# A change to a kernel

A Trainium2 kernel in raw Bass for eight cores. Each change is traced through the code before it is run; then its result is given, and at the end why.

## The inputs

From the reference program:

~~~python
D_MODEL = 2048
BATCH = 16
SEQ = 2048
DEPTH = 1
HEAD_DIM = 128
ATTN_PATTERNS = ((128, 1), (512, 4), (2048, 16))
N_GROUPS = len(ATTN_PATTERNS)
HEADS_PER_GROUP = 4
ATTN_QKV = N_GROUPS * HEADS_PER_GROUP * HEAD_DIM
ATTN_OUT = HEADS_PER_GROUP * HEAD_DIM
BLK = 128
CONV_WIDTH = 1024
CONV_K = 3
MEM_LEN = 256
MEM_HEADS = 4
MEM_HEAD_DIM = 256
MEM_W = MEM_HEADS * MEM_HEAD_DIM
N_BRANCH = 3
EPS = 1e-6
SPLIT_SIZES = (ATTN_QKV, ATTN_QKV, ATTN_QKV, ATTN_OUT,
               CONV_WIDTH, CONV_WIDTH, CONV_WIDTH, CONV_WIDTH,
               MEM_W, MEM_W, N_BRANCH * D_MODEL)
IN_COLS = int(sum(SPLIT_SIZES))
SPLIT_IDX = [int(i) for i in np.cumsum(SPLIT_SIZES)[:-1]]
kernel_name = "hybrid_dilated_attn_shortconv_memory_gated_merge"
def setup_inputs(seed: int = 0) -> dict:
    key = jax.random.key(seed)
    ks = jax.random.split(key, 16)
    f32 = jnp.float32
    def w(k, shape, fan_in):
        return jax.random.normal(k, shape, f32) * (fan_in ** -0.5)
    def gain(k, shape):
        return 1.0 + 0.02 * jax.random.normal(k, shape, f32)
    return {
        "x": jax.random.normal(ks[0], (BATCH, SEQ, D_MODEL), f32),
        "mem": jax.random.normal(ks[1], (BATCH, MEM_LEN, D_MODEL), f32),
        "norm_g": gain(ks[2], (D_MODEL,)),
        "mem_norm_g": gain(ks[3], (D_MODEL,)),
        "w_in": w(ks[4], (D_MODEL, IN_COLS), D_MODEL),
        "attn_q_norm": gain(ks[5], (N_GROUPS, HEAD_DIM)),
        "attn_k_norm": gain(ks[6], (N_GROUPS, HEAD_DIM)),
        "conv_w": w(ks[7], (CONV_K, CONV_WIDTH), CONV_K),
        "mem_w_kv": w(ks[8], (D_MODEL, 2 * MEM_W), D_MODEL),
        "mem_q_norm": gain(ks[9], (MEM_HEAD_DIM,)),
        "mem_k_norm": gain(ks[10], (MEM_HEAD_DIM,)),
        "w_br_attn": w(ks[11], (ATTN_OUT, D_MODEL), ATTN_OUT),
        "w_br_conv": w(ks[12], (CONV_WIDTH, D_MODEL), CONV_WIDTH),
        "w_br_mem": w(ks[13], (MEM_W, D_MODEL), MEM_W),
        "w_out": w(ks[14], (D_MODEL, D_MODEL), D_MODEL),
    }
~~~

## The kernel

This version passes the check below. Parts that the changes do not touch are left out, as marked.

~~~python
import contextlib
import numpy as np
import ml_dtypes
import concourse.bass as bass
import concourse.mybir as mybir
from concourse.bass_utils import run_bass_kernel_spmd
F32 = mybir.dt.float32
BF16 = mybir.dt.bfloat16
AF = mybir.ActivationFunctionType
ALU = mybir.AluOpType
S = 2048
D = 2048
NKC = 16
INC = 17408
EPS = 1e-6
NW = 6
DEPTH = NW - 1
C_Q, C_K, C_V, C_ZA = 0, 1536, 3072, 4608
C_CB, C_CC, C_CV, C_CZ = 5120, 6144, 7168, 8192
C_MQ, C_MZ, C_G = 9216, 10240, 11264
DIL = (1, 4, 16)
# ... lines 22 to 38 left out
        self.dry = dry
# ... lines 40 to 126 left out
def build(nseq=2, debug=False):
    nc = bass.Bass("TRN2", target_bir_lowering=False)
    def din(name, shape, dt=F32):
        return nc.dram_tensor(name, list(shape), dt, kind="ExternalInput").ap()
# ... lines 131 to 137 left out
    conv_w = din("conv_w", [3, 1024])
    mem_w_kv = din("mem_w_kv", [D, 2048])
    mem_q_norm = din("mem_q_norm", [256])
    mem_k_norm = din("mem_k_norm", [256])
    w_br_attn = din("w_br_attn", [512, D])
    w_br_conv = din("w_br_conv", [1024, D])
    w_br_mem = din("w_br_mem", [1024, D])
    w_out = din("w_out", [D, D])
# ... lines 146 to 151 stand in the diff
        dbg = nc.dram_tensor("dbg", [128, 36 * 2048], BF16, kind="ExternalOutput").ap()
    def dscr(name, nblk, nk):
        return nc.dram_tensor(name, [nblk, 128, nk, 128], BF16, kind="Internal").ap()
    ws = {
        "in": dscr("ws_in", 136, 16),
        "kv": dscr("ws_kv", 16, 16),
# ... lines 158 to 173 left out
    with es:
        def sb(name, shape, dt):
            return es.enter_context(nc.sbuf_tensor(name, list(shape), dt))
        hT = sb("hT", [128, 16, 2048], BF16)
        bo = sb("bo", [128, 20, 2048], BF16)
        Db = sb("Db", [128, 4, 2048], BF16)
        wp = sb("wp", [128, NW, 2048], BF16)
        tmp = sb("tmp", [128, 7, 512], F32)
        ub = sb("ub", [128, 2, 514], F32)
        ident = sb("ident", [128, 128], BF16)
# ... lines 184 to 189 stand in the diff
        gmq = sb("gmq", [128, 2], F32)
        gmk = sb("gmk", [128, 2], F32)
        cw = sb("cw", [128, 3, 8], F32)
        sml = sb("sml", [128, 16], F32)
        psb = [es.enter_context(nc.psum_tensor("ps%d" % i, [128, 512], F32)) for i in range(8)]
        def sem(name):
            return es.enter_context(nc.semaphore(name))
        eng_sems = {e: [sem("s_%s_%d" % (e, i)) for i in range(6)] for e in ("pe", "act", "dve", "pool")}
        eng_sems["sp"] = []
        ch_w = _Chan([sem("c_w%d" % i) for i in range(NW)])
# ... lines 200 to 205 left out
        def emit_all(P, plan):
            ps_idle = list(range(8))
            def ps_alloc():
                assert ps_idle, "all psum banks live"
                return ps_idle.pop(0)
            def ps_free(i):
                assert i not in ps_idle
                ps_idle.append(i)
            def PSB(i):
                return ("ps", i)
            def T(i):
                return tmp[:, i, :]
            def TB(i):
                return tmp[:, i, :].bitcast(BF16)
            def TK(i):
                return ("tmp", i)
            def BO(j, c=None):
                return ("bo", j) if c is None else ("bo", j, c)
            def mm(out, lhsT, rhs, start, stop, reads, writes):
                P.op("pe", lambda e: e.matmul(out, lhsT, rhs, start=start, stop=stop, skip_group_check=True),
                     reads, writes)
# ... lines 227 to 235 left out
            def tt(eng, out, in0, in1, op, reads, writes):
                P.op(eng, lambda e: e.tensor_tensor(out=out, in0=in0, in1=in1, op=op), reads, writes)
            def stt(out, in0, scalar, in1, op0, op1, reads, writes):
                P.op("dve", lambda e: e.scalar_tensor_tensor(out=out, in0=in0, scalar=scalar, in1=in1,
                                                             op0=op0, op1=op1), reads, writes)
            def ts(eng, out, in0, scalar1, op0, reads, writes):
                P.op(eng, lambda e: e.tensor_scalar(out=out, in0=in0, scalar1=scalar1, scalar2=None, op0=op0),
                     reads, writes)
            def cp(eng, out, in_, reads, writes):
                if eng == "act":
                    P.op("act", lambda e: e.activation(out=out, in_=in_, func=AF.Copy), reads, writes)
                else:
                    P.op(eng, lambda e: e.tensor_copy(out=out, in_=in_), reads, writes)
# ... lines 249 to 255 stand in the diff
            def w_issue(n):
                desc = plan[n]
                slot = n % NW
                off = 0
                for (name, j) in desc:
                    nk = wnk[name]
                    dst = wp[:, slot, off * 128:(off + nk) * 128]
# ... lines 263 to 266 left out
            def w_prefetch(limit):
                w_convert_upto(limit + CONV_AHEAD - NW)
                while wst["issued"] < min(len(plan), limit):
                    w_issue(wst["issued"])
                    wst["issued"] += 1
            def wget_group(descs, hold=0):
# ... lines 273 to 290 left out
            def wget(*desc):
                return wget_group([desc])[0]
            conv_done = set()
            def convert(name, j, gate):
# ... lines 295 to 297 left out
                dst = ws[name][j]
                src = wsrc[name][j // 4, j % 4] if name == "out" else wsrc[name][j]
                P.dma("pool", lambda e: e.dma_start(out=dst, in_=src), ch_cv, reads=gate, writes=[("ws", name, j)])
            def cdma(dst, src, key):
                P.dma("sp", lambda e: e.dma_start(out=dst, in_=src, allow_slow_non_contiguous=True), ch_c, writes=[key])
            def constants():
                with nc.allow_non_contiguous_dma(reason="tiny const loads"):
                    cdma(gq[:], attn_q_norm.rearrange("g e -> e g"), "gq")
# ... lines 306 to 311 stand in the diff
            if not P.dry:
                cdma(ident[:], c_ident, "ident")
                P.op("dve", lambda e: e.memset(ones[:], 1.0), writes=["ones"])
            def norm_transpose(tiles, xslots, eng, first):
                nx = len(xslots)
                xs = [bo[:, k:k + 2, :].rearrange("p a b -> p (a b)").bitcast(F32) for k in xslots]
                xk = [[BO(k), BO(k + 1)] for k in xslots]
                if first:
# ... lines 320 to 329 left out
                def gain(i):
# ... lines 331 to 345 left out
                def turned(i):
                    s = i % 2
                    dstT, col, dst_keys = tiles[i][2:5]
# ... lines 349 to 378 left out
            def HT(*cs):
                return [("hT", half, c) for half in range(2) for c in cs]
            def proj_fm(wv, wk, c):
                b_ = ps_alloc()
                for kc in range(NKC):
                    mm(psb[b_][:], wv[:, kc, :], hT[:, kc, c * 512:(c + 1) * 512], kc == 0, kc == NKC - 1,
                       [wk] + HT(c), [PSB(b_)])
                return b_
            def rms_a(banks, t_sq):
                sqv = TB(t_sq)
                for i, b_ in enumerate(banks):
                    act(sqv[:, i * 512:(i + 1) * 512], psb[b_][:], AF.Square, [], [PSB(b_), TK(t_sq)])
            def rms_b1(banks, t_sq):
                sqv = TB(t_sq)
                n = len(banks)
                sb_ = ps_alloc()
                for i in range(n):
# ... lines 396 to 407 stand in the diff
            def flush_pending():
                todo = pend[:]
                del pend[:]
# ... lines 411 to 417 stand in the diff
                rr["n"] += 1
                t_sq, t_r = (0, 1) if k == 0 else (5, 4)
# ... lines 420 to 426 stand in the diff
                act(T(t), psb[zb][:], AF.Exp, [], [PSB(zb), TK(t)], scale=-1.0)
                act(T(t), T(t), AF.Ln, [], [TK(t)], bias=1.0)
                act(T(t), T(t), AF.Exp, [], [TK(t)], scale=-1.0)
            ykeys = []
            MK = [("mT", k) for k in range(4)]
            MV = [("mT", k) for k in range(4, 8)]
            def memrows(si):
# ... lines 434 to 437 left out
            def norms(si, xslots, eng):
                mhT, MH = memrows(si)
                tiles = [(x[si, i * 128:(i + 1) * 128, :], norm_g, hT, i * 128, [[("hT", 0, i // 4)], [("hT", 1, i // 4)]])
                         for i in range(16)]
                tiles += [(mem[si, i * 128:(i + 1) * 128, :], mem_norm_g, mhT, i * 128, [MH, MH]) for i in range(2)]
                return norm_transpose(tiles, xslots, eng, si == 0)
            for si in range(nseq):
# ... lines 445 to 447 left out
                def mem_keys(mh):
                    banks = []
                    for e in range(2):
                        wv, wk = wget(("kv", mh * 2 + e))
                        b_ = ps_alloc()
# ... lines 453 to 457 left out
                    if not P.dry:
# ... lines 459 to 462 left out
                        sb_ = ps_alloc()
# ... lines 464 to 495 left out
                def convw(j):
                    return wget_group([[("in", (cb_ + j * 128) // 128)] for cb_ in (C_CZ, C_CB, C_CC, C_CV)])
                def conv_block(j, wts):
                    (wZ, kZ), (wB, kB), (wC, kC), (wV, kV) = wts
                    for c in range(4):
# ... lines 501 to 518 left out
                        tt("dve", u[:, 2:514], psb[bV][:], u[:, 2:514], ALU.mult, [], [PSB(bV), uk])
                        ps_free(bV)
                        if c < 3:
                            cp("pool", un[:, 0:2], u[:, 512:514], [uk], [unk])
                        ts("pool", T(2), u[:, 2:514], cw[:, 0, j:j + 1], ALU.mult, [uk, "cw"], [TK(2)])
                        stt(T(2), u[:, 1:513], cw[:, 1, j:j + 1], T(2), ALU.mult, ALU.add, [uk, "cw"], [TK(2)])
                        stt(T(2), u[:, 0:512], cw[:, 2, j:j + 1], T(2), ALU.mult, ALU.add, [uk, "cw"], [TK(2)])
# ... lines 526 to 734 stand in the diff
                MP = [[("mT", 12), ("mT", 13)], [("mT", 14), ("mT", 15)]]
                def mem_q(u):
                    qb = []
                    for e in range(2):
                        qb.append(proj_fm(u["wq"][e][0], u["wq"][e][1], u["c"]))
                        act(sqt[:, e * 512:(e + 1) * 512], psb[qb[e]][:], AF.Square, [], [PSB(qb[e])] + MSQ)
                    u["qb"] = qb
                def mem_rms(u):
                    sb_ = ps_alloc()
                    for e in range(2):
                        mm(psb[sb_][:], ones[:], sqt[:, e * 512:(e + 1) * 512], e == 0, e == 1, ["ones"] + MSQ,
                           [PSB(sb_)])
                    rms_b2(u["qb"], sb_, [gmq[:, 0:1], gmq[:, 1:2]], [mqt[:, 0:512], mqt[:, 512:1024]],
                           [MMQ, MMQ], 256, 0)
                def mem_scores(u):
                    mh = u["mh"]
# ... lines 751 to 756 left out
                    for mt in range(2):
                        act(pT[:, mt * 512:(mt + 1) * 512], psb[stb[mt]][:], AF.Exp, [], [PSB(stb[mt])] + pk,
                            scale=256 ** -0.5)
                        ps_free(stb[mt])
                def mem_values(u):
                    mh = u["mh"]
                    pk, pT = MP[u["n"] % 2], pts[u["n"] % 2]
                    mob = [ps_alloc(), ps_alloc()]
                    dnb = ps_alloc()
                    for mt in range(2):
                        mm(psb[dnb][:], ones[:], pT[:, mt * 512:(mt + 1) * 512], mt == 0, mt == 1, ["ones"] + pk,
                           [PSB(dnb)])
                    for e in range(2):
                        for mt in range(2):
                            mm(psb[mob[e]][:], mv[:, mt, mh * 256 + e * 128:mh * 256 + (e + 1) * 128],
                               pT[:, mt * 512:(mt + 1) * 512], mt == 0, mt == 1, MV + pk, [PSB(mob[e])])
# ... lines 773 to 817 stand in the diff
                    P.dma("sp", lambda e: e.dma_start(out=dbg[:, 0:16 * 2048], in_=hT[:].rearrange("p a b -> p (a b)")),
                          ch_st, reads=HT(0, 1, 2, 3), writes=["dbg0"])
                    P.dma("sp", lambda e: e.dma_start(out=dbg[:, 16 * 2048:36 * 2048],
                                                      in_=bo[:].rearrange("p a b -> p (a b)")),
                          ch_st, reads=[BO(j) for j in range(20)], writes=["dbg1"])
                mT = Db[:].rearrange("p a b -> p (a b)").rearrange("p (k t) -> p k t", t=512)
# ... lines 824 to 921 left out
        plan = emit_all(Prog(dry=True), None)
        P = Prog(dry=False)
        emit_all(P, plan)
        P.analyze(eng_sems)
        with nc.Block() as block:
            @block.tensor
            def _(e):
                P.emit("pe", e)
            @block.scalar
            def _(e):
                P.emit("act", e)
            @block.vector
            def _(e):
                P.emit("dve", e)
            @block.gpsimd
            def _(e):
                P.emit("pool", e)
            @block.sync
            def _(e):
                P.emit("sp", e)
    return nc
def _consts():
    bf = ml_dtypes.bfloat16
    k = np.arange(128)[:, None]
    q = np.arange(128)[None, :]
# ... lines 947 to 956 stand in the diff
           "mem_q_norm", "mem_k_norm", "w_br_attn", "w_br_conv", "w_br_mem", "w_out")
def kernel(**inputs):
    ncores = 8
    x = np.ascontiguousarray(np.asarray(inputs["x"], dtype=np.float32))
    mem = np.ascontiguousarray(np.asarray(inputs["mem"], dtype=np.float32))
    B = x.shape[0]
    nseq = B // ncores
# ... lines 964 to 974 left out
~~~

## The check

Each version is built for the chip and then run in the instruction-level simulator with its race detector on. The run must end, and the outputs must be finite and agree with the reference within bounds. A version can fail by a data race, a semaphore race, a deadlock, NaN or inf, wrong values, a read of memory that it has not written, or a refusal by the build. The simulator fills memory that was never written with NaN and refuses most reads of bytes that still belong to an earlier tile.

## Change 1, to the kernel above

~~~diff
--- before.py
+++ after.py
@@ -146,6 +146,7 @@
     c_ident = din("c_ident", [128, 128], BF16)
     c_m01 = din("c_m01", [128, 512], BF16)
     c_m2 = din("c_m2", [128, 512], BF16)
+    c_m0 = din("c_m0", [128, 512], BF16)
     y = nc.dram_tensor("y", [nseq, S, D], F32, kind="ExternalOutput").ap()
     dbg = None
     if debug:
@@ -184,6 +185,7 @@
         ones = sb("ones", [128, 128], BF16)
         m01 = sb("m01", [128, 512], BF16)
         m2 = sb("m2", [128, 512], BF16)
+        m0 = sb("m0", [128, 512], BF16)
         pc = sb("pc", [128, 1024], BF16)
         gq = sb("gq", [128, 3], F32)
         gk = sb("gk", [128, 3], F32)
@@ -249,7 +251,8 @@
             wst = {"req": [], "issued": 0, "consumed": 0, "conv": 0, "cap": NW, "gate": []}
             CONV_AHEAD = 32
             def w_convert_upto(n):
-                while wst["conv"] < min(len(plan), n, wst["cap"]):
+                paced = wst["cap"] + 3 * max(0, wst["consumed"] - NW) // 2
+                while wst["conv"] < min(len(plan), n, paced):
                     for (name, j) in plan[wst["conv"]]:
                         convert(name, j, wst["gate"])
                     wst["conv"] += 1
@@ -306,6 +309,7 @@
                     cdma(gk[:], attn_k_norm.rearrange("g e -> e g"), "gk")
                     cdma(m01[:], c_m01, "m01")
                     cdma(m2[:], c_m2, "m2")
+                    cdma(m0[:], c_m0, "m0")
                     cdma(cw[:], conv_w.rearrange("j (c p) -> p j c", p=128), "cw")
                     cdma(gmq[:], mem_q_norm.rearrange("(e p) -> p e", p=128), "gmq")
                     cdma(gmk[:], mem_k_norm.rearrange("(e p) -> p e", p=128), "gmk")
@@ -396,12 +400,13 @@
                     mm(psb[sb_][:], ones[:], sqv[:, i * 512:(i + 1) * 512], i == 0, i == n - 1,
                        ["ones", TK(t_sq)], [PSB(sb_)])
                 return sb_
-            def rms_b2(banks, sb_, gains, outs, out_keys, ndim, t_r):
+            def rms_b2(banks, sb_, gains, outs, out_keys, ndim, t_r, view=None):
+                view = view or (lambda a: a)
                 act(T(t_r), psb[sb_][:], AF.Ln, [], [PSB(sb_), TK(t_r)], scale=1.0 / ndim, bias=EPS)
                 ps_free(sb_)
                 act(T(t_r), T(t_r), AF.Exp, [], [TK(t_r)], scale=-0.5)
                 for i, b_ in enumerate(banks):
-                    stt(outs[i], psb[b_][:], gains[i], T(t_r), ALU.mult, ALU.mult,
+                    stt(outs[i], view(psb[b_][:]), gains[i], view(T(t_r)), ALU.mult, ALU.mult,
                         [TK(t_r)] + gains_keys, [PSB(b_)] + out_keys[i])
                     ps_free(b_)
             pend = []
@@ -411,7 +416,8 @@
                 for f in todo:
                     f()
             rr = {"n": 0}
-            def qk_chunk(wv, wk, c, gain, out, out_key):
+            def qk_chunk(wv, wk, c, gain, dst, out_key):
+                out, view = dst
                 b_ = proj_fm(wv, wk, c)
                 flush_pending()
                 k = rr["n"] % 2
@@ -420,7 +426,7 @@
                 rms_a([b_], t_sq)
                 def fin():
                     sb_ = rms_b1([b_], t_sq)
-                    rms_b2([b_], sb_, [gain], [out], [out_key], 128, t_r)
+                    rms_b2([b_], sb_, [gain], [out], [out_key], 128, t_r, view)
                 pend.append(fin)
             gains_keys = ["gq", "gk", "gmq", "gmk"]
             def silu_exp(zb, t):
@@ -526,209 +532,6 @@
                         tt("pool", bo[:, 4 + j, c * 512:(c + 1) * 512], T(2), T(3), ALU.mult, [TK(2), TK(3)],
                            [BO(4 + j)])
                         yield
-                MEMSTEPS = (((mem_keys, 0), (mem_keys, 1)), ((mem_keys, 2), (mem_keys, 3), (mem_vals, 0)),
-                            ((mem_vals, 1),))
-                for h in range(4):
-                    if si == 0 and h:
-                        for f_, k_ in MEMSTEPS[h - 1]:
-                            f_(k_)
-                    qT = [bo[:, 12 + g, :] for g in range(3)]
-                    kT = [bo[:, 15 + g, :] for g in range(3)]
-                    Vt = [v_.rearrange("p (j e) -> p j e", e=128) for v_ in (bo[:, 18, :], bo[:, 19, :], Db[:, 2, :])]
-                    VK = [[BO(18)], [BO(19)], [("mT", k_) for k_ in range(8, 12)]]
-                    szc = Db[:, 3, :]
-                    ZK = [("mT", k_) for k_ in range(12, 16)]
-                    if si == 0 and h == 0:
-                        wqk = wget_group([[("in", (cb_ + g * 512) // 128)] for g in range(3) for cb_ in (C_Q, C_K)],
-                                         hold=NW)
-                        if not P.dry:
-                            nrm = norms(0, (0, 2, 4, 6), "sp")
-                            next(nrm)
-                            constants()
-                            for i in range(4):
-                                next(nrm)
-                                next(nrm)
-                                w_prefetch(i + 1)
-                            next(nrm)
-                            for c in range(4):
-                                wst["gate"] = [("hT", 1, c)]
-                                wst["cap"] = NW + 2 * c if c < 3 else len(plan)
-                                w_convert_upto(CONV_AHEAD)
-                                for i, (wv, wk) in enumerate(wqk):
-                                    g, which = i // 2, i % 2
-                                    qk_chunk(wv, wk, c, (gq, gk)[which][:, g:g + 1],
-                                             (qT, kT)[which][g][:, c * 512:(c + 1) * 512],
-                                             [BO((12, 15)[which] + g)])
-                                    if c == 0:
-                                        w_prefetch(min(NW, i + 5))
-                                    if c == 3:
-                                        w_prefetch(NW + i + 1)
-                                    if 0 < i < 5:
-                                        next(nrm, None)
-                                    if i < 4:
-                                        next(nrm, None)
-                    for g in range(3):
-                        for which, cbase, dst, gn, gkey in ((0, C_Q, qT[g], gq, "gq"), (1, C_K, kT[g], gk, "gk")):
-                            if si == 0 and h == 0:
-                                continue
-                            wv, wk = wget(("in", (cbase + g * 512 + h * 128) // 128))
-                            if P.dry:
-                                continue
-                            for c in range(4):
-                                qk_chunk(wv, wk, c, gn[:, g:g + 1], dst[:, c * 512:(c + 1) * 512],
-                                         [BO((12 if which == 0 else 15) + g)])
-                        wv, wk = wget(("in", (C_V + g * 512 + h * 128) // 128))
-                        if P.dry:
-                            continue
-                        d = DIL[g]
-                        nbg_ = 16 // d
-                        for jg in range(4):
-                            b_ = ps_alloc()
-                            for jj in range(4):
-                                j = jg * 4 + jj
-                                r, blk = j // nbg_, j % nbg_
-                                st = blk * 128 * d + r
-                                for kc in range(NKC):
-                                    mm(psb[b_][:, jj * 128:(jj + 1) * 128], hT[:, kc, st:st + 127 * d + 1:d],
-                                       wv[:, kc, :], jj == 0 and kc == 0, jj == 3 and kc == NKC - 1,
-                                       [wk] + HT(*((jg,) if d == 1 else (jj,) if d == 4 else range(4))), [PSB(b_)])
-                            flush_pending()
-                            cp("act" if jg % 2 == 0 else "dve", Vt[g][:, jg * 4:(jg + 1) * 4, :],
-                               psb[b_][:].rearrange("p (j e) -> p j e", e=128), [], [PSB(b_)] + VK[g])
-                            ps_free(b_)
-                    wv, wk = wget(("in", (C_ZA + h * 128) // 128))
-                    if P.dry:
-                        convw(2 * h)
-                        convw(2 * h + 1)
-                        continue
-                    for c in range(4):
-                        b_ = proj_fm(wv, wk, c)
-                        flush_pending()
-                        silu_exp(b_, 2 + c % 2)
-                        tt("dve", szc[:, c * 512:(c + 1) * 512], psb[b_][:], T(2 + c % 2), ALU.mult, [TK(2 + c % 2)],
-                           [PSB(b_)] + ZK)
-                        ps_free(b_)
-                    P2 = [TB(6)[:, 0:1024], pc[:]]
-                    P2K = [TK(6), "pc"]
-                    def fronts2():
-                        out = []
-                        for i in range(4):
-                            sc = [(j * 128, 128, kT[2][:, r:2048:16], qT[2][:, r:2048:16])
-                                  for j, r in enumerate(range(4 * i, 4 * i + 4))]
-                            out.append((sc, P2[i // 2][:, (i % 2) * 512:(i % 2) * 512 + 512], P2K[i // 2], m2[:], "m2", 2))
-                        return out
-                    def back2(c):
-                        vals, sums = [], []
-                        for half in range(2):
-                            pv3 = P2[half].rearrange("p (r q) -> p r q", q=128)[:, :, c * 32:(c + 1) * 32]
-                            for j in range(8):
-                                r = half * 8 + j
-                                vals.append(([(r, 512, 16)], Vt[2][:, r, :], pv3[:, j, :], P2K[half]))
-                            sums.append(((half * 8, 8), pv3, P2K[half]))
-                        return vals, sums, 2
-                    def job0(c, p_, pv_, key):
-                        b0 = 4 * c + 2 * p_
-                        K = lambda b: kT[0][:, b * 128:(b + 1) * 128]
-                        Q = lambda b, n: qT[0][:, b * 128:(b + n) * 128]
-                        sc, vals = [], []
-                        o0 = 2 * p_ * 128
-                        if b0 >= 1:
-                            sc.append((0, 128, K(b0 - 1), Q(b0, 1)))
-                            vals.append(([(o0, o0 + 128, 1)], Vt[0][:, b0 - 1, :], pv_[:, 0:128], key))
-                        sc.append((128, 256, K(b0), Q(b0, 2)))
-                        sc.append((384, 128, K(b0 + 1), Q(b0 + 1, 1)))
-                        vals.append(([(o0, o0 + 256, 1)], Vt[0][:, b0, :], pv_[:, 128:384], key))
-                        vals.append(([(o0 + 128, o0 + 256, 1)], Vt[0][:, b0 + 1, :], pv_[:, 384:512], key))
-                        p4 = pv_.rearrange("p (a b q) -> p a b q", a=2, b=2)
-                        sums = [(slice(o0, o0 + 256), p4[:, :, 1, :], key)]
-                        if b0 >= 1:
-                            sums.append((slice(o0, o0 + 256), p4[:, :, 0, :], key))
-                        else:
-                            sums.append((slice(o0 + 128, o0 + 256), p4[:, 1, 0, :], key))
-                        return sc, (vals, sums, 0)
-                    def job1(c, p_, pv_, key):
-                        sc, vals = [], []
-                        for qi in range(2):
-                            r = 2 * p_ + qi
-                            qa = qT[1][:, c * 512 + r:(c + 1) * 512:4]
-                            for w_, kb in ((0, c - 1), (1, c)):
-                                if kb < 0:
-                                    continue
-                                col = (2 * qi + w_) * 128
-                                sc.append((col, 128, kT[1][:, kb * 512 + r:(kb + 1) * 512:4], qa))
-                                vals.append(([(r, 512, 4)], Vt[1][:, r * 4 + kb, :], pv_[:, col:col + 128], key))
-                        p4 = pv_.rearrange("p (a b q) -> p a b q", a=2, b=2)
-                        sums = [((2 * p_, 2), p4[:, :, w_, :], key) for w_ in ((0, 1) if c else (1,))]
-                        return sc, (vals, sums, 1)
-                    fronts, backs = [], []
-                    for f_ in fronts2():
-                        fronts.append(f_)
-                        backs.append(None)
-                    for c in range(4):
-                        for kind in range(4):
-                            slot_ = (0, 5, 1)[len(fronts) % 3]
-                            pv_ = TB(slot_)[:, 0:512]
-                            sc, bk = (job0 if kind < 2 else job1)(c, kind % 2, pv_, TK(slot_))
-                            fronts.append((sc, pv_, TK(slot_), m01[:], "m01", 0 if kind < 2 else 1))
-                            if kind == 3:
-                                backs.append((c, [bk, back2(c)], False, True))
-                            else:
-                                backs.append((c, [bk], kind == 0, False))
-                    cstate = {}
-                    def job_front(idx):
-                        sc, pv_, key, mask, mkey, g_ = fronts[idx]
-                        sb_ = ps_alloc()
-                        for ti, (o_, n_, ka, qa) in enumerate(sc):
-                            mm(psb[sb_][:, o_:o_ + n_], ka, qa, ti == 0, ti == len(sc) - 1,
-                               [BO(12 + g_), BO(15 + g_)], [PSB(sb_)])
-                        act(pv_, psb[sb_][:], AF.Exp, [], [PSB(sb_), key], scale=128 ** -0.5)
-                        ps_free(sb_)
-                        tt("dve", pv_, pv_, mask, ALU.mult, [mkey], [key])
-                    def job_back(idx):
-                        if backs[idx] is None:
-                            return
-                        c, parts, opens, closes = backs[idx]
-                        if opens:
-                            cstate[c] = (ps_alloc(), ps_alloc())
-                        numb, denb = cstate[c]
-                        for pi, (vals, sums, g_) in enumerate(parts):
-                            first, last = opens and pi == 0, closes and pi == len(parts) - 1
-                            for i, ((sl,), va, rhs, key) in enumerate(vals):
-                                mm(psb[numb][:, slice(*sl)], va, rhs, first and i == 0, last and i == len(vals) - 1,
-                                   [key] + VK[g_], [PSB(numb)])
-                            for i, (oc, rhs, key) in enumerate(sums):
-                                if isinstance(oc, tuple):
-                                    o_ = psb[denb][:].rearrange("p (q r) -> p r q", r=16 if g_ == 2 else 4)
-                                    o_ = o_[:, oc[0]:oc[0] + oc[1], :]
-                                elif oc.stop - oc.start == 256:
-                                    o_ = psb[denb][:, oc].rearrange("p (a q) -> p a q", a=2)
-                                else:
-                                    o_ = psb[denb][:, oc]
-                                mm(o_, ones[:], rhs, first and i == 0, last and i == len(sums) - 1,
-                                   [key, "ones"], [PSB(denb)])
-                        if closes:
-                            act(T(4), psb[denb][:], AF.Ln, [], [PSB(denb), TK(4)])
-                            ps_free(denb)
-                            act(T(4), T(4), AF.Exp, [], [TK(4)], scale=-1.0)
-                            tt("dve", T(4), T(4), szc[:, c * 512:(c + 1) * 512], ALU.mult, ZK, [TK(4)])
-                            tt("dve", bo[:, h, c * 512:(c + 1) * 512], psb[numb][:], T(4), ALU.mult, [TK(4)],
-                               [PSB(numb), BO(h)])
-                            ps_free(numb)
-                    flush_pending()
-                    NJ = len(fronts)
-                    def attention():
-                        for idx in range(NJ + 2):
-                            if idx < NJ:
-                                job_front(idx)
-                            if idx >= 2:
-                                job_back(idx - 2)
-                            yield
-                    steps = attention()
-                    for j in (2 * h, 2 * h + 1):
-                        for _ in conv_block(j, convw(j)):
-                            next(steps, None)
-                    for _ in steps:
-                        pass
                 sqt, mqt = Db[:, 2, 0:1024], Db[:, 2, 1024:2048]
                 pts = [Db[:, 3, 0:1024], Db[:, 3, 1024:2048]]
                 MSQ, MMQ = [("mT", 8), ("mT", 9)], [("mT", 10), ("mT", 11)]
@@ -773,45 +576,282 @@
                     act(T(1), psb[dnb][:], AF.Ln, [], [PSB(dnb), TK(1)])
                     ps_free(dnb)
                     u["mob"] = mob
+                def mem_z(u):
+                    u["zb"] = []
+                    for e in range(2):
+                        zb = proj_fm(u["wz"][e][0], u["wz"][e][1], u["c"])
+                        u["zb"].append(zb)
+                        act(T(2 + e), psb[zb][:], AF.Exp, [], [PSB(zb), TK(2 + e)], scale=-1.0)
+                        act(T(2 + e), T(2 + e), AF.Ln, [], [TK(2 + e)], bias=1.0)
                 def mem_gate(u):
                     mh, c = u["mh"], u["c"]
                     cs = slice(c * 512, (c + 1) * 512)
-                    zbs = []
                     for e in range(2):
-                        zb = proj_fm(u["wz"][e][0], u["wz"][e][1], c)
-                        zbs.append(zb)
                         t = 2 + e
-                        act(T(t), psb[zb][:], AF.Exp, [], [PSB(zb), TK(t)], scale=-1.0)
-                        act(T(t), T(t), AF.Ln, [], [TK(t)], bias=1.0)
                         tt("dve", T(t), T(t), T(1), ALU.add, [TK(1)], [TK(t)])
+                        act(T(t), T(t), AF.Exp, [], [TK(t)], scale=-1.0)
                     for e in range(2):
-                        t, zb, mb = 2 + e, zbs[e], u["mob"][e]
-                        act(T(t), T(t), AF.Exp, [], [TK(t)], scale=-1.0)
+                        t, zb, mb = 2 + e, u["zb"][e], u["mob"][e]
                         tt("dve", T(t), psb[zb][:], T(t), ALU.mult, [], [PSB(zb), TK(t)])
                         ps_free(zb)
                         tt("dve", bo[:, 12 + mh * 2 + e, cs], psb[mb][:], T(t), ALU.mult, [TK(t)],
                            [PSB(mb), BO(12 + mh * 2 + e)])
                         ps_free(mb)
-                prev = None
-                nun = 0
+                def mem_wq(mh, hold):
+                    return wget_group([[("in", (C_MQ + mh * 256 + e * 128) // 128)] for e in range(2)], hold=hold)
+                MEMSTEPS = (((mem_keys, 0), (mem_keys, 1)), ((mem_keys, 2), (mem_keys, 3), (mem_vals, 0)),
+                            ((mem_vals, 1),))
+                def qk_dst(g, which, row, c):
+                    if g == 0:
+                        if which:
+                            return row[:, c * 512:(c + 1) * 512], None
+                        v = row[:, c * 512:(c + 1) * 512].rearrange("p (r i) -> p i r", r=4)
+                        return v, lambda a: a.rearrange("p (i r) -> p i r", r=4)
+                    d = DIL[g]
+                    v = row.rearrange("p (r i) -> p i r", r=d)[:, c * 512 // d:(c + 1) * 512 // d, :]
+                    return v, lambda a: a.rearrange("p (i r) -> p i r", r=d)
+                for h in range(4):
+                    if si == 0 and h:
+                        for f_, k_ in MEMSTEPS[h - 1]:
+                            f_(k_)
+                    qT = [bo[:, 12 + g, :] for g in range(3)]
+                    kT = [bo[:, 15 + g, :] for g in range(3)]
+                    Vt = [v_.rearrange("p (j e) -> p j e", e=128) for v_ in (bo[:, 18, :], bo[:, 19, :], Db[:, 2, :])]
+                    VK = [[BO(18)], [BO(19)], [("mT", k_) for k_ in range(8, 12)]]
+                    szc = Db[:, 3, :]
+                    ZK = [("mT", k_) for k_ in range(12, 16)]
+                    if si == 0 and h == 0:
+                        wqk = wget_group([[("in", (cb_ + g * 512) // 128)] for g in range(3) for cb_ in (C_Q, C_K)],
+                                         hold=NW)
+                        if not P.dry:
+                            nrm = norms(0, (0, 2, 4, 6), "sp")
+                            next(nrm)
+                            constants()
+                            for i in range(4):
+                                next(nrm)
+                                next(nrm)
+                                w_prefetch(i + 1)
+                            next(nrm)
+                            for c in range(4):
+                                wst["gate"] = [("hT", 1, c)]
+                                wst["cap"] = NW + 1 + 3 * c
+                                w_convert_upto(CONV_AHEAD)
+                                for i, (wv, wk) in enumerate(wqk):
+                                    g, which = i // 2, i % 2
+                                    qk_chunk(wv, wk, c, (gq, gk)[which][:, g:g + 1],
+                                             qk_dst(g, which, (qT, kT)[which][g], c),
+                                             [BO((12, 15)[which] + g)])
+                                    if c == 0:
+                                        w_prefetch(min(NW, i + 5))
+                                    if c == 3:
+                                        w_prefetch(NW + i + 1)
+                                    if 0 < i < 5:
+                                        next(nrm, None)
+                                    if i < 4:
+                                        next(nrm, None)
+                    for g in range(3):
+                        for which, cbase, dst, gn, gkey in ((0, C_Q, qT[g], gq, "gq"), (1, C_K, kT[g], gk, "gk")):
+                            if si == 0 and h == 0:
+                                continue
+                            wv, wk = wget(("in", (cbase + g * 512 + h * 128) // 128))
+                            if P.dry:
+                                continue
+                            for c in range(4):
+                                qk_chunk(wv, wk, c, gn[:, g:g + 1], qk_dst(g, which, dst, c),
+                                         [BO((12 if which == 0 else 15) + g)])
+                        wv, wk = wget(("in", (C_V + g * 512 + h * 128) // 128))
+                        if P.dry:
+                            continue
+                        d = DIL[g]
+                        nbg_ = 16 // d
+                        for jg in range(4):
+                            b_ = ps_alloc()
+                            for jj in range(4):
+                                j = jg * 4 + jj
+                                r, blk = j // nbg_, j % nbg_
+                                st = blk * 128 * d + r
+                                for kc in range(NKC):
+                                    mm(psb[b_][:, jj * 128:(jj + 1) * 128], hT[:, kc, st:st + 127 * d + 1:d],
+                                       wv[:, kc, :], jj == 0 and kc == 0, jj == 3 and kc == NKC - 1,
+                                       [wk] + HT(*((jg,) if d == 1 else (jj,) if d == 4 else range(4))), [PSB(b_)])
+                            flush_pending()
+                            cp("act" if jg % 2 == 0 else "dve", Vt[g][:, jg * 4:(jg + 1) * 4, :],
+                               psb[b_][:].rearrange("p (j e) -> p j e", e=128), [], [PSB(b_)] + VK[g])
+                            ps_free(b_)
+                    wv, wk = wget(("in", (C_ZA + h * 128) // 128))
+                    if P.dry:
+                        convw(2 * h)
+                        convw(2 * h + 1)
+                        if h == 3:
+                            mem_wq(0, 4)
+                        continue
+                    for c in range(4):
+                        b_ = proj_fm(wv, wk, c)
+                        flush_pending()
+                        silu_exp(b_, 2 + c % 2)
+                        tt("dve", szc[:, c * 512:(c + 1) * 512], psb[b_][:], T(2 + c % 2), ALU.mult, [TK(2 + c % 2)],
+                           [PSB(b_)] + ZK)
+                        ps_free(b_)
+                    P2 = [TB(6)[:, 0:1024], pc[:]]
+                    P2K = [TK(6), "pc"]
+                    def as_blocks(v):
+                        return v.rearrange("p (b r i) -> p b r i", r=4, i=32)
+                    def fronts2():
+                        out = []
+                        for i in range(4):
+                            sc = [(j * 128, 128, kT[2][:, r * 128:(r + 1) * 128], qT[2][:, r * 128:(r + 1) * 128])
+                                  for j, r in enumerate(range(4 * i, 4 * i + 4))]
+                            out.append((sc, P2[i // 2][:, (i % 2) * 512:(i % 2) * 512 + 512], P2K[i // 2], m2[:], "m2", 2))
+                        return out
+                    def by_class(b, r0, n):
+                        return b[:, r0 * 128:(r0 + n) * 128]
+                    def by_block(b, b0, n):
+                        return b.rearrange("p (r b i) -> p b r i", r=4, b=4)[:, b0:b0 + n]
+                    def back2(c):
+                        vals, sums = [], []
+                        for half in range(2):
+                            pv3 = P2[half].rearrange("p (r q) -> p r q", q=128)[:, :, c * 32:(c + 1) * 32]
+                            for j in range(8):
+                                r = half * 8 + j
+                                pos = slice(r % 4 * 128 + r // 4, (r % 4 + 1) * 128, 4)
+                                vals.append((lambda b, pos=pos: b[:, pos], Vt[2][:, r, :], pv3[:, j, :], P2K[half]))
+                                sums.append((lambda b, pos=pos: b[:, pos], pv3[:, j, :], P2K[half]))
+                        return vals, sums, 2
+                    def job0(c, p_, pv_, key):
+                        b0 = 4 * c + 2 * p_
+                        K = lambda b: kT[0][:, b * 128:(b + 1) * 128]
+                        Q = lambda b, n: by_block(qT[0][:, c * 512:(c + 1) * 512], b - 4 * c, n)
+                        B = lambda b, n: lambda a: by_block(a, b, n)
+                        sc, vals = [], []
+                        o0 = 2 * p_
+                        pb = pv_.rearrange("p (b r i) -> p b r i", b=4, r=4)
+                        if b0 >= 1:
+                            sc.append((0, 128, K(b0 - 1), Q(b0, 1)))
+                            vals.append((B(o0, 1), Vt[0][:, b0 - 1, :], pb[:, 0:1], key))
+                        sc.append((128, 256, K(b0), Q(b0, 2)))
+                        sc.append((384, 128, K(b0 + 1), Q(b0 + 1, 1)))
+                        vals.append((B(o0, 2), Vt[0][:, b0, :], pb[:, 1:3], key))
+                        vals.append((B(o0 + 1, 1), Vt[0][:, b0 + 1, :], pb[:, 3:4], key))
+                        sums = [(B(o0, 2), pb[:, 1:4:2], key)]
+                        if b0 >= 1:
+                            sums.append((B(o0, 2), pb[:, 0:3:2], key))
+                        else:
+                            sums.append((B(o0 + 1, 1), pb[:, 2:3], key))
+                        return sc, (vals, sums, 0)
+                    def job1(c, p_, pv_, key):
+                        sc, vals = [], []
+                        for qi in range(2):
+                            r = 2 * p_ + qi
+                            qa = qT[1][:, r * 512 + c * 128:r * 512 + (c + 1) * 128]
+                            for w_, kb in ((0, c - 1), (1, c)):
+                                if kb < 0:
+                                    continue
+                                col = (2 * qi + w_) * 128
+                                sc.append((col, 128, kT[1][:, r * 512 + kb * 128:r * 512 + (kb + 1) * 128], qa))
+                                vals.append((lambda a, r=r: by_class(a, r, 1), Vt[1][:, r * 4 + kb, :],
+                                             pv_[:, col:col + 128], key))
+                        p4 = pv_.rearrange("p (a b q) -> p a b q", a=2, b=2)
+                        sums = [(lambda a: by_class(a, 2 * p_, 2).rearrange("p (a q) -> p a q", a=2), p4[:, :, w_, :], key)
+                                for w_ in ((0, 1) if c else (1,))]
+                        return sc, (vals, sums, 1)
+                    fronts, backs = [], []
+                    for f_ in fronts2():
+                        fronts.append(f_)
+                        backs.append(None)
+                    for c in range(4):
+                        for kind in range(4):
+                            slot_ = (0, 5, 1)[len(fronts) % 3]
+                            pv_ = TB(slot_)[:, 0:512]
+                            sc, bk = (job0 if kind < 2 else job1)(c, kind % 2, pv_, TK(slot_))
+                            fronts.append((sc, pv_, TK(slot_), *((m0[:], "m0", 0) if kind < 2 else (m01[:], "m01", 1))))
+                            if kind == 3:
+                                backs.append((c, [bk, back2(c)], False, True))
+                            else:
+                                backs.append((c, [bk], kind == 0, False))
+                    cstate = {}
+                    def job_front(idx):
+                        sc, pv_, key, mask, mkey, g_ = fronts[idx]
+                        sb_ = ps_alloc()
+                        for ti, (o_, n_, ka, qa) in enumerate(sc):
+                            o4 = psb[sb_][:, o_:o_ + n_]
+                            mm(as_blocks(o4) if g_ == 0 else o4, ka, qa, ti == 0, ti == len(sc) - 1,
+                               [BO(12 + g_), BO(15 + g_)], [PSB(sb_)])
+                        act(pv_, psb[sb_][:], AF.Exp, [], [PSB(sb_), key], scale=128 ** -0.5)
+                        ps_free(sb_)
+                        tt("dve", pv_, pv_, mask, ALU.mult, [mkey], [key])
+                    def job_back(idx):
+                        if backs[idx] is None:
+                            return
+                        c, parts, opens, closes = backs[idx]
+                        if opens:
+                            cstate[c] = (ps_alloc(), ps_alloc())
+                        numb, denb = cstate[c]
+                        for pi, (vals, sums, g_) in enumerate(parts):
+                            first, last = opens and pi == 0, closes and pi == len(parts) - 1
+                            for i, (pos, va, rhs, key) in enumerate(vals):
+                                mm(pos(psb[numb][:]), va, rhs, first and i == 0, last and i == len(vals) - 1,
+                                   [key] + VK[g_], [PSB(numb)])
+                            for i, (pos, rhs, key) in enumerate(sums):
+                                mm(pos(psb[denb][:]), ones[:], rhs, first and i == 0, last and i == len(sums) - 1,
+                                   [key, "ones"], [PSB(denb)])
+                        if closes:
+                            act(T(4), psb[denb][:], AF.Ln, [], [PSB(denb), TK(4)])
+                            ps_free(denb)
+                            act(T(4), T(4), AF.Exp, [], [TK(4)], scale=-1.0)
+                            t4 = T(4).rearrange("p (r i) -> p r i", r=4)
+                            turn = lambda a: a[:, c * 512:(c + 1) * 512].rearrange("p (i r) -> p r i", r=4)
+                            tt("dve", t4, t4, turn(szc), ALU.mult, ZK, [TK(4)])
+                            tt("dve", turn(bo[:, h, :]), psb[numb][:].rearrange("p (r i) -> p r i", r=4), t4, ALU.mult, [TK(4)],
+                               [PSB(numb), BO(h)])
+                            ps_free(numb)
+                    flush_pending()
+                    NJ = len(fronts)
+                    def attention():
+                        for idx in range(NJ + 2):
+                            if idx < NJ:
+                                job_front(idx)
+                            if idx >= 2:
+                                job_back(idx - 2)
+                            yield
+                    steps = attention()
+                    for j in (2 * h, 2 * h + 1):
+                        wc = convw(j)
+                        if j == 7:
+                            wqs = mem_wq(0, 4)
+                        for n_, _ in enumerate(conv_block(j, wc)):
+                            next(steps, None)
+                            if j == 7 and n_ == 10:
+                                prev = {"n": 0, "mh": 0, "c": 0, "wq": wqs}
+                                mem_q(prev)
+                            elif j == 7 and n_ == 12:
+                                mem_rms(prev)
+                            elif j == 7 and n_ == 14:
+                                mem_scores(prev)
+                    for _ in steps:
+                        pass
+                nun = 1
                 for mh in range(4):
-                    wqs = wget_group([[("in", (C_MQ + mh * 256 + e * 128) // 128)] for e in range(2)],
-                                     hold=2 if mh else 0)
-                    wzs = wget_group([[("in", (C_MZ + mh * 256 + e * 128) // 128)] for e in range(2)], hold=4)
+                    if mh:
+                        wqs = mem_wq(mh, 2)
+                    wzs = wget_group([[("in", (C_MZ + mh * 256 + e * 128) // 128)] for e in range(2)],
+                                     hold=4 if mh else 2)
                     if P.dry:
                         continue
                     for c in range(4):
+                        if mh == 0 and c == 0:
+                            prev["wz"] = wzs
+                            continue
                         u = {"n": nun, "mh": mh, "c": c, "wq": wqs, "wz": wzs}
                         nun += 1
                         mem_q(u)
-                        if prev is not None:
-                            mem_values(prev)
+                        mem_values(prev)
                         mem_rms(u)
-                        if prev is not None:
-                            mem_gate(prev)
+                        mem_z(prev)
+                        mem_gate(prev)
                         mem_scores(u)
                         prev = u
                 if not P.dry:
+                    mem_z(prev)
                     mem_values(prev)
                     mem_gate(prev)
                 if debug and si == 0 and not P.dry:
@@ -947,10 +987,13 @@
     prev = (k >= q).astype(np.float32)
     cur = (k <= q).astype(np.float32)
     m01 = np.concatenate([prev, cur, prev, cur], axis=1)
+    turn = np.arange(128).reshape(32, 4).T.reshape(-1)
+    m0 = np.concatenate([prev[:, turn], cur[:, turn], prev[:, turn], cur[:, turn]], axis=1)
     m2 = np.concatenate([cur, cur, cur, cur], axis=1)
     return {
         "c_ident": np.eye(128, dtype=np.float32).astype(bf),
         "c_m01": m01.astype(bf),
+        "c_m0": m0.astype(bf),
         "c_m2": m2.astype(bf),
     }
 _WNAMES = ("norm_g", "mem_norm_g", "w_in", "attn_q_norm", "attn_k_norm", "conv_w", "mem_w_kv",
~~~

### Trace

1. Hunks in diff order.
   - A DRAM input `c_m0` is added, with an SBUF tensor `m0` of [128, 512] BF16 (1024 bytes per partition), a constant load, and a host array `c_m0`.
   - `w_convert_upto` gets a growing cap, `paced`, and the startup cap becomes `NW + 1 + 3 * c`.
   - `rms_b2` gets `view`, and `qk_chunk` takes `dst`, a pair of output and view.
   - The attention block moves below the memory helpers. q and k are stored by residue class: `qk_dst` writes rows 12 to 17 of `bo`, while `fronts2`, `job0`, `job1` and `back2` read contiguous runs. The output banks hold class-major columns, turned back in the closing part of `job_back`.
   - `mem_z` is split from `mem_gate`, and the first memory unit starts inside conv block 7 with `mem_wq(0, 4)`.

2. Is there SBUF space for `m0`? Bytes per partition: hT 65536, bo 81920, Db 16384, wp 24576, tmp 14336, ub 4112, ident 256, ones 256, m01 1024, m2 1024, m0 1024, pc 2048, gq 12, gk 12, gmq 8, gmk 8, cw 96, sml 64. The sum is 212696. The Trainium skill's SBUF page gives about 208 KiB usable after the descriptor scratch. The margin is thin, roughly 100 to 300 bytes. With each tensor rounded to 32 bytes the total is 212800, which also fits. Any small constants that the builder itself holds are not printed, so a little risk remains.

3. Who writes `m0` before its first read? `cdma(m0[:], c_m0, "m0")` writes it under key "m0", and `job_front` reads it with `[mkey]` equal to "m0". The host supplies `c_m0` under the same name. Its column order is `np.arange(128).reshape(32, 4).T`, so position r*32+i is query 4i+r. This is the order in which `as_blocks` lays out a 128-column block (r=4, i=32). The mask agrees.

4. Could conversion fall behind weight issue? At c = 0 the cap is 7 and `w_prefetch` asks for at most 6. At c = 3 the cap is 16 and the prefetch reaches NW + 5 + 1 = 12. Later, `paced` adds 3 entries for every 2 consumed beyond 6, while issue stays within about 6 of consumption. The inside of `wget_group` is left out, but these counts leave room.

5. `qk_dst` and its consumer, by hand.
   - g = 0, query, c = 0: `row[:, 0:512].rearrange("p (r i) -> p i r", r=4)` has shape [128, 128, 4]. The view `"p (i r) -> p i r"` of a [128, 512] bank is also [128, 128, 4]. Token 4i+r goes to column r*128+i. This matches the read in `by_block`.
   - g = 0, key: the output is [128, 512] with view None, which `rms_b2` turns into the identity. Shapes agree.
   - g = 1, query, c = 0: d = 4, and the line is `v = row.rearrange("p (r i) -> p i r", r=d)[:, c * 512 // d:(c + 1) * 512 // d, :]`. The row has 2048 columns, so the rearranged shape is [128, 4, 512], with r in dimension 1. The slice on dimension 1 is 0:128, yet that dimension has only 4 entries.

6. Can that slice be meant? The bounds c*512/d to (c+1)*512/d count i positions: 128 per chunk for d = 4, 32 for d = 16. They suit an "i r" order, where dimension 1 would have 512 or 128 entries. In the printed order they index r.
   - Were the bound clamped, c = 0 would give [128, 4, 512], or 2048 elements per partition.
   - The other operands of the `stt`, `view(psb[b_][:])` and `view(T(t_r))`, are [128, 128, 4], or 512 elements. Neither shape nor count agrees.
   - For c = 1 the slice is 128:256, wholly past the 4 entries.
   - For g = 2 the shape is [128, 16, 128], and the slices are 0:32, 32:64, 64:96 and 96:128 against 16 entries. The same mismatch appears.

7. Does any line avoid this path? In the dry pass the calls stand behind `if not P.dry` or after `if P.dry: continue`, so the plan is produced. In the real pass, si = 0, h = 0, c = 0, i = 2 gives g = 1, which = 0. `qk_dst(g, which, (qT, kT)[which][g], c)` is evaluated at once as an argument, while the program is being assembled. Should the slice survive, the `scalar_tensor_tensor` emitted by `fin` has an output that does not fit its inputs. No printed line repairs the order. This is met on every build, before simulation.

8. The remaining places, briefly. For `back2`, local token r+16i has class r%4 and index r//4+4i; `slice(r % 4 * 128 + r // 4, (r % 4 + 1) * 128, 4)` names those 32 columns. `job1` reads column r*512+c*128, which would be right for a class-major row.

9. The early memory unit. NJ = 20, so attention takes 22 steps. If `conv_block` yields four times per chunk (some of its lines are left out), block 6 takes 16 and block 7 finishes the rest by n_ = 5. `mem_q` at n_ = 10 then overwrites `Db[:, 2]`, where `Vt[2]` is no longer needed. `hold=4` keeps the four conv slots beside two new ones: 6 of 6. The dry pass calls `convw(6)`, `convw(7)`, `mem_wq(0, 4)` in the same order as the real one.

10. The memory loop. For mh = 0, c = 0, `prev["wz"] = wzs` is set before the next unit calls `mem_z(prev)`. At the peak, qb 2, mob 2 and dnb 1 make 5 banks. `mem_z` writes tmp slots 2 and 3, and `mem_gate` adds slot 1, which `mem_values` filled.

11. Weighing. The SBUF margin is thin but positive, and the reordering of attention and memory is sound. The certain fault is the dimension order in `qk_dst` for g = 1 and 2: the slice runs beyond a dimension of 4 or 16, and any clamped result cannot match the [128, 128, 4] or [128, 32, 16] inputs. The forecast is a refusal while the kernel is built. The unprinted rules of slicing leave a small chance that it is reported as an out-of-bounds access.

Verdict before the run: the build refuses it (chance of passing: 3 in 100).

### Result

The version passed the check. It also gave the right result on a Trainium2 chip.

## Why change 1 passed

A near version was refused by the build:

~~~text
AssertionError: scalar_tensor_tensor: out lowers to [[40960, 128], [128, 4], [1, 32], [32, 4]], which has 3 free dimensions of more than one element; the compiler back end takes at most two besides the partition dimension (contiguous dimensions merge: slice or rearrange the operand so that they do, or issue one scalar_tensor_tensor per outer index) (the compiler back end: "ScalarTensorTensor instruction requires 2D or 3D inputs")
  line 970, in build: @block.vector
  line 972, in _: P.emit("dve", e)
  line 122, in emit: inst = o.fn(eng)
  line 241, in <lambda>: P.op("dve", lambda e: e.scalar_tensor_tensor(out=out, in0=in0, scalar=scalar, in1=in1,
~~~

From that version to this one:

~~~diff
--- before.py
+++ after.py
@@ -606,6 +606,6 @@
                         if which:
                             return row[:, c * 512:(c + 1) * 512], None
-                        v = row[:, c * 512:(c + 1) * 512].rearrange("p (b r i) -> p b i r", b=4, r=4)
-                        return v, lambda a: a.rearrange("p (b i r) -> p b i r", b=4, r=4)
+                        v = row[:, c * 512:(c + 1) * 512].rearrange("p (r i) -> p i r", r=4)
+                        return v, lambda a: a.rearrange("p (i r) -> p i r", r=4)
                     d = DIL[g]
                     v = row.rearrange("p (r i) -> p i r", r=d)[:, c * 512 // d:(c + 1) * 512 // d, :]
@@ -695,4 +695,6 @@
                     P2 = [TB(6)[:, 0:1024], pc[:]]
                     P2K = [TK(6), "pc"]
+                    def as_blocks(v):
+                        return v.rearrange("p (b r i) -> p b r i", r=4, i=32)
                     def fronts2():
                         out = []
@@ -719,5 +721,5 @@
                         b0 = 4 * c + 2 * p_
                         K = lambda b: kT[0][:, b * 128:(b + 1) * 128]
-                        Q = lambda b, n: qT[0][:, b * 128:(b + n) * 128]
+                        Q = lambda b, n: by_block(qT[0][:, c * 512:(c + 1) * 512], b - 4 * c, n)
                         B = lambda b, n: lambda a: by_block(a, b, n)
                         sc, vals = [], []
@@ -772,5 +774,6 @@
                         sb_ = ps_alloc()
                         for ti, (o_, n_, ka, qa) in enumerate(sc):
-                            mm(psb[sb_][:, o_:o_ + n_], ka, qa, ti == 0, ti == len(sc) - 1,
+                            o4 = psb[sb_][:, o_:o_ + n_]
+                            mm(as_blocks(o4) if g_ == 0 else o4, ka, qa, ti == 0, ti == len(sc) - 1,
                                [BO(12 + g_), BO(15 + g_)], [PSB(sb_)])
                         act(pv_, psb[sb_][:], AF.Exp, [], [PSB(sb_), key], scale=128 ** -0.5)
~~~

The easiest place to break was the gained write of the group 0 query. `stt(outs[i], view(psb[b_][:]), gains[i], view(T(t_r)), ...)` emits `scalar_tensor_tensor`, and the message says it takes at most two free dimensions of more than one element besides the partition. The rule comes from the message.

The near version turned each 128-column block with `"p (b r i) -> p b i r"`. Its output lowered to [128, 4], [1, 32], [32, 4], which is three free dimensions, and the build refused it.

The passing line `rearrange("p (r i) -> p i r", r=4)` turns the whole 512-column chunk. Its output has i with step 1 and count 128, and r with step 128 and count 4: two dimensions. The inputs under the view are contiguous.

The block dimension then moves to the matmul. `by_block(qT[0][:, c * 512:(c + 1) * 512], b - 4 * c, n)` reads block, class and position, and `as_blocks(o4)` gives the bank the same shape; this version built and ran with that. Token 4i+r of a block lands at r*32+i, the order that `turn` gives `m0`.

For groups 1 and 2 the output is two-dimensional as well: 128 by 4 and 32 by 16.

The trace in hindsight. Step 5 went wrong, and steps 6, 7 and 11 rest on it. It took dimension 1 of the group 1 view to be r, with 4 entries, so that `[:, c * 512 // d:(c + 1) * 512 // d, :]` ran out of range. With i in dimension 1 the slice is 128 of 512 positions for d = 4 and 32 of 128 for d = 16. The output is then [128, 128, 4] or [128, 32, 16], the shape of the partner view `"p (i r) -> p i r"`. The quoted pattern itself ends in `p i r`, so the printed order is i, then r, against what steps 5 and 6 say. Step 6 itself noted that the bounds count i positions; rechecking the axis order against that partner would have closed the suspicion.

No step counted the free dimensions of the `stt` operands, the rule that refused the near version. Step 9 also left uncounted the two query banks that `mem_q` holds from n_ = 10 to n_ = 12 beside the conv banks. Its step count depends on unprinted yields. Step 1 is too broad: the group 0 keys stay in token order, and `job0` reads its queries through `by_block` in runs of 32.

To carry over. When a change stores a `scalar_tensor_tensor` result in a permuted order, write out each operand's step and count list: at most two free dimensions may remain after merging. Check a slice's bounds against the axis that the partner view puts in the same place.
